# A change to a kernel

A Trainium2 kernel in raw Bass. Each change is traced through the code before it is run; then its result is given, and at the end why.

## The inputs

From the reference program:

~~~python
D_MODEL = 1024
BATCH = 1
SEQ = 256
DEPTH = 2
D_RNN = 1408
RNN_BLOCKS = 16
RNN_BW = D_RNN // RNN_BLOCKS
CONV_WIDTH = 4
LRU_C = 8.0
N_HEADS = 16
HEAD_DIM = 64
N_KV_GROUPS = 4
HEADS_PER_GROUP = N_HEADS // N_KV_GROUPS
CMP_BLOCK = 32
CMP_STRIDE = 16
CMP_HIDDEN = 256
SEL_BLOCK = 64
N_SEL = 16
WINDOW = 512
Q_BLOCK = 128
SEL_Q_BLOCK = 32
FORCE_SCORE = 1.0e4
ROPE_THETA = 10000.0
NSA_IN = N_HEADS * HEAD_DIM + 6 * N_KV_GROUPS * HEAD_DIM + 3 * N_HEADS
D_FF = 3584
N_EXPERTS = 8
TOP_K = 2
RMS_EPS = 1e-6
kernel_name = "hybrid_rglru_nsa_moe_trunk"
_drawn_inputs = setup_inputs
def setup_inputs(seed: int = 0) -> dict:
    key = jax.random.key(seed)
    ks = iter(jax.random.split(key, 40))
    n_a = (DEPTH + 1) // 2
    n_b = DEPTH // 2
    f32 = jnp.float32
    def nrm(shape, fan_in):
        return jax.random.normal(next(ks), shape, f32) * (fan_in ** -0.5)
    def small(shape, s=0.02):
        return jax.random.normal(next(ks), shape, f32) * s
    u = jax.random.uniform(next(ks), (n_a, D_RNN), f32, minval=0.9, maxval=0.999)
    s = u ** (1.0 / LRU_C)
    lam = jnp.log(s) - jnp.log1p(-s)
    return {
        "x": jax.random.normal(next(ks), (BATCH, SEQ, D_MODEL), f32),
        "norm_mix": 1.0 + small((DEPTH, D_MODEL), 0.05),
        "norm_ffn": 1.0 + small((DEPTH, D_MODEL), 0.05),
        "norm_final": 1.0 + small((D_MODEL,), 0.05),
        "lru_w_in": nrm((n_a, D_MODEL, 2 * D_RNN), D_MODEL),
        "lru_b_in": small((n_a, 2 * D_RNN)),
        "lru_conv_w": nrm((n_a, CONV_WIDTH, D_RNN), CONV_WIDTH),
        "lru_conv_b": small((n_a, D_RNN)),
        "lru_w_a": nrm((n_a, RNN_BLOCKS, RNN_BW, RNN_BW), RNN_BW),
        "lru_b_a": small((n_a, D_RNN), 0.1),
        "lru_w_i": nrm((n_a, RNN_BLOCKS, RNN_BW, RNN_BW), RNN_BW),
        "lru_b_i": small((n_a, D_RNN), 0.1),
        "lru_lambda": lam,
        "lru_w_out": nrm((n_a, D_RNN, D_MODEL), D_RNN),
        "lru_b_out": small((n_a, D_MODEL)),
        "nsa_w_in": nrm((n_b, D_MODEL, NSA_IN), D_MODEL),
        "nsa_cmp_pe": small((n_b, 2, CMP_BLOCK, HEAD_DIM), 0.1),
        "nsa_cmp_w1": nrm((n_b, 2, CMP_BLOCK * HEAD_DIM, CMP_HIDDEN), CMP_BLOCK * HEAD_DIM),
        "nsa_cmp_w2": nrm((n_b, 2, CMP_HIDDEN, HEAD_DIM), CMP_HIDDEN),
        "nsa_w_out": nrm((n_b, N_HEADS * HEAD_DIM, D_MODEL), N_HEADS * HEAD_DIM),
        "ffn_w_gate": nrm((n_a, D_MODEL, D_FF), D_MODEL),
        "ffn_w_up": nrm((n_a, D_MODEL, D_FF), D_MODEL),
        "ffn_w_down": nrm((n_a, D_FF, D_MODEL), D_FF),
        "moe_w_router": nrm((n_b, D_MODEL, N_EXPERTS), D_MODEL),
        "moe_w_gate": nrm((n_b, N_EXPERTS, D_MODEL, D_FF), D_MODEL),
        "moe_w_up": nrm((n_b, N_EXPERTS, D_MODEL, D_FF), D_MODEL),
        "moe_w_down": nrm((n_b, N_EXPERTS, D_FF, D_MODEL), D_FF),
    }
def setup_inputs(seed=0):
    import zlib
    import numpy as np
    out = dict(_drawn_inputs(seed))
    spreads = {}
    factors = {}
    for name, (base, spread) in spreads.items():
        noise = np.random.default_rng([zlib.crc32(name.encode()), seed]).standard_normal(out[name].shape)
        drawn = base * np.exp(spread * noise) if base else spread * noise
        out[name] = __import__('jax').numpy.asarray(drawn.astype(out[name].dtype))
    for name, factor in factors.items():
        out[name] = (out[name] * factor).astype(out[name].dtype)
    return out
~~~

## The kernel

This version passes the check below. Parts that the changes do not touch are left out, as marked.

~~~python
from contextlib import ExitStack
import concourse.bass as bass
from concourse import mybir
F32 = mybir.dt.float32
F32R = mybir.dt.float32r
BF16 = mybir.dt.bfloat16
U32 = mybir.dt.uint32
I32 = mybir.dt.int32
ALU = mybir.AluOpType
ACT = mybir.ActivationFunctionType
AX = mybir.AxisListType.X
P = 128
D = 1024
KD = D // P
S = 256
TB = S // P
RNN = 1408
RT = RNN // P
# ... lines 19 to 21 left out
FF = 3584
NCH = FF // P
E = 8
CAP = 96
MAXOV = 5
H, G, HP, DH = 16, 4, 4, 64
# ... lines 28 to 36 left out
NS = 7
SW = 3072
TURN = 2 * NS
HALF = NCH // TURN
SLOT_TURNS = NCH // NS
# ... lines 42 to 55 left out
LRU_ORDER = [("lru", 0), ("lru", 1), ("lru", 2), ("lru", 3)] + [("bd", i) for i in range(BD_ITEMS)] + \
            [("lru", 4), ("lru", 5), ("lru", 6), ("lru", 7)] + [("lout", i) for i in range(4)]
NSA_ORDER = [("qkv", i) for i in range(NIN)] + [("cmp", i) for i in range(3)] + [("nout", i) for i in range(3)]
STATIC_SLOTS = 5
SLOT = {it: n % STATIC_SLOTS for order in (LRU_ORDER, NSA_ORDER) for n, it in enumerate(order)}
SLOT.update({(kind, c): c % NS for kind in ("ffn", "moe") for c in range(NCH)})
SPLITS = [("lru", i) for i in range(8)] + [("lout", i) for i in range(4)] + [("ffn", c) for c in range(NCH)] + \
         [("qkv", i) for i in range(NIN)] + [("nout", i) for i in range(3)] + [("moe", 0), ("moe", 1)]
SPLIT = {it: q for q, it in enumerate(SPLITS)}
Q_LOUT, Q_FFN, Q_QKV, Q_NOUT, Q_MOE = [SPLIT[(kind, 0)] for kind in ("lout", "ffn", "qkv", "nout", "moe")]
AHEAD = 2
RAW = [("bd", i) for i in range(BD_ITEMS)] + [("cmp", i) for i in range(3)]
def nth_load(kind, i):
    loads = LRU_ORDER + [("ffn", c) for c in range(NCH)] + NSA_ORDER + [("moe", c) for c in range(NCH)]
    n = loads.index((kind, i))
    return sum(1 for it in loads[:n + 1] if SLOT[it] == SLOT[(kind, i)])
def predecessor(kind, i):
    loads = LRU_ORDER + [("ffn", c) for c in range(NCH)] + NSA_ORDER + [("moe", c) for c in range(NS)]
    n = loads.index((kind, i))
    before = [it for it in loads[:n] if SLOT[it] == SLOT[(kind, i)]]
    return before[-1] if before else None
def build(nc, x, consts, params, rows, w_lru, w_bd, w_lout, w_ffn, w_qkv, w_cmp, w_nout, w_moe, out):
    with ExitStack() as ctx:
        def sb(name, shape, dt=F32):
            return ctx.enter_context(nc.sbuf_tensor(name, shape, dt))
        ring = sb("ring", [P, NS * SW])
        wh = sb("wh", [P, 2, SW], F32R)
        wl = sb("wl", [P, 2, SW], F32R)
        work = sb("work", [P, 7168])
        xs = sb("xs", [P, TB, D])
# ... lines 86 to 90 left out
        row = sb("row", [P, 2, D])
# ... lines 92 to 95 left out
        act_g = ah[:, 0:2, :]
        hid = ah[:, 2:4, :]
        hidh = sb("hidh", [P, 2, S], F32R)
        hidl = sb("hidl", [P, 2, S], F32R)
        rt = sb("rt", [P, 360])
        ovt = sb("ovt", [P, 8], I32)
        topi = sb("topi", [P, TB, 8], U32)
        ps = ctx.enter_context(nc.psum_tensor("ps", [P, 8, 512], F32))
# ... lines 104 to 107 left out
        def ring_slot(s):
            return ring[:, s * SW:(s + 1) * SW]
        def item(kind, i):
            return ring_slot(SLOT[(kind, i)])
# ... lines 112 to 116 left out
        th_t = by_tile(ring_slot(5)[:, 0:RT * S])
        u_t = by_tile(ring_slot(6)[:, 0:RT * S])
        xr_t = [arena[:, 260 * i:260 * i + CONV - 1 + S] for i in range(2)]
        groups = ((0, 8), (8, RT))
# ... lines 121 to 171 left out
        def sem(name):
            return ctx.enter_context(nc.semaphore(name))
        class on:
# ... lines 175 to 177 left out
            wh_done = sem("wh_done")
            wl_done = sem("wl_done")
            wh2_done = sem("wh2_done")
            wl2_done = sem("wl2_done")
            used = sem("used")
# ... lines 183 to 201 left out
            th_read = sem("th_read")
            a_done = sem("a_done")
            u_done = sem("u_done")
            sqrt_done = sem("sqrt_done")
            sqrt_used = sem("sqrt_used")
# ... lines 207 to 213 left out
            bias_done = sem("bias_done")
            x_done = sem("x_done")
            gu_ready = sem("gu_ready")
            silu_done = sem("silu_done")
            hid_ready = sem("hid_ready")
            hidT_ps = sem("hidT_ps")
            hh_done = sem("hh_done")
            hl_done = sem("hl_done")
# ... lines 222 to 262 left out
            ov_ready = sem("ov_ready")
# ... lines 264 to 272 left out
            comb_done = sem("comb_done")
            dve_step = sem("dve_step")
        landed = [ctx.enter_context(nc.semaphore(f"landed{s}")) for s in range(NS)]
        row_in = [ctx.enter_context(nc.semaphore(f"row_in{i}")) for i in range(2)]
        block = ctx.enter_context(nc.Block())
        def weights(eng, kind, i):
            eng.wait_ge(landed[SLOT[(kind, i)]], 16 * nth_load(kind, i))
        @block.sync
        def _(sp):
# ... lines 282 to 293 stand in the diff
            sp.dma_start(con[:, :], consts).then_inc(on.const_in, 16)
            sp.dma_start(row[:, 0, :], rows[0:1, :].to_broadcast([P, D])).then_inc(row_in[0], 16)
            sp.dma_start(par[:, :], params).then_inc(on.const_in, 16)
            for n, (kind, i) in enumerate(LRU_ORDER):
                load(kind, i)
                if n == 3:
                    sp.dma_start(row[:, 1, :], rows[1:2, :].to_broadcast([P, D])).then_inc(row_in[1], 16)
            for c in range(NS):
# ... lines 302 to 307 stand in the diff
                    sp.dma_start(ring_slot(c), w_ffn[bass.ds(turn * NS + c, 1)].rearrange("a p n -> p (a n)")
                                 ).then_inc(landed[c], 16)
            for kind, i in NSA_ORDER:
                load(kind, i)
            for c in (0, 1, 3, 4, 5, 6, 2):
# ... lines 313 to 318 stand in the diff
                    sp.dma_start(ring_slot(c), w_moe[bass.ds(turn * NS + c, 1)].rearrange("a p n -> p (a n)")
                                 ).then_inc(landed[c], 16)
            sp.wait_ge(on.ov_ready, 1)
# ... lines 322 to 328 stand in the diff
                with sp.Fori(0, further) as k:
                    e = sp.value_load(ovt[0:1, bass.ds(k + 1, 1)], min_val=0, max_val=E - 1)
                    after = sp.value_load(ovt[0:1, bass.ds(k + 2, 1)], min_val=0, max_val=E - 1)
                    for c in range(AHEAD, NCH + AHEAD):
                        s = c % NS
                        chunk = e * NCH + c if c < NCH else after * NCH + (c - NCH)
                        sp.wait_ge(on.wl2_done, k * NCH + (Q_MOE + E * NCH + c - NS + 1))
                        sp.dma_start(ring_slot(s), w_moe[bass.ds(chunk, 1)].rearrange("a p n -> p (a n)")
                                     ).then_inc(landed[s], 16)
        @block.tensor
        def _(pe):
# ... lines 340 to 345 left out
            def flip(o, a, n=P):
                return nc.tensor.transpose(o, a, ident[0:n, 0:n])
            def piece(q, i):
                if i < 2:
                    pe.wait_ge(on.wl_done, 2 * q + i + 1)
                else:
                    pe.wait_ge(on.wl2_done, q + 1)
# ... lines 353 to 371 left out
            def lru_tile(t, bank):
# ... lines 373 to 376 left out
                for k in range(KD):
                    first, last = mm3(ps[:, bank, 0:S], wv[:, k, :], lv[:, k, :], hTh[:, k, :], hTl[:, k, :],
                                      k == 0, k == KD - 1)
                    if k == 0 and t and t % 3 == 0:
                        first.then_inc(on.used, 1)
# ... lines 382 to 406 left out
            for j in range(RT):
                if j >= 4:
                    pe.wait_ge(on.gate_done, j - 3)
                lru_tile(RT + j, j % 4).then_inc(on.gate_ps, 1)
            for k in range(RT):
# ... lines 412 to 415 left out
                for b in range(TB):
                    for h in range(2):
# ... lines 418 to 421 left out
                        if b == h == 0 and k % 3 == 0:
                            first.then_inc(on.used, 1)
                last.then_inc(on.y_used, 1)
            mm(ps[:, 0, 0:512], zer[:, 0:P], zer[:, :]).then_inc(on.used, 1)
# ... lines 426 to 428 left out
            def dense_gate_up(par_, split_at):
                pe.wait_ge(on.wl_done, split_at)
# ... lines 431 to 435 left out
                last.then_inc(on.gu_ready, 1)
            def dense_down(par_, split_at):
                pe.wait_ge(on.wl2_done, split_at)
# ... lines 439 to 444 left out
                last.then_inc(on.used, 1)
            dense_gate_up(0, 2 * (Q_FFN + 1))
            with pe.Fori(0, NCH // 4 - 1) as r:
                for c in range(1, 5):
                    dense_gate_up(c % 2, r * 8 + 2 * (Q_FFN + c + 1))
                    pe.wait_ge(on.hl_done, r * 4 + c)
                    dense_down((c - 1) % 2, r * 4 + (Q_FFN + c))
            for c in range(NCH - 3, NCH):
                dense_gate_up(c % 2, 2 * (Q_FFN + c + 1))
                pe.wait_ge(on.hl_done, c)
                dense_down((c - 1) % 2, Q_FFN + c)
            pe.wait_ge(on.hl_done, NCH)
            dense_down(1, Q_FFN + NCH)
            norm_transposes(2)
            def project(g):
                q = Q_QKV + g
                n = CG if g < NIN - 1 else QKV - CG * (NIN - 1)
                for b in range(TB):
# ... lines 463 to 468 left out
                    for k in range(KD):
# ... lines 470 to 475 left out
                        if g and b == k == 0:
                            first.then_inc(on.used, 1)
# ... lines 478 to 498 left out
            def compress(w):
                pe.wait_ge(on.flat_done, 2 * (w + 1))
                for i in range(16):
# ... lines 502 to 506 left out
                    if t == 0:
                        last.then_inc(on.used, 1)
# ... lines 509 to 623 left out
            for k in range(KD):
# ... lines 625 to 635 left out
                if k % 3 == 2 or k == KD - 1:
                    last.then_inc(on.used, 1)
# ... lines 638 to 656 left out
            def expert_gate_up(par_, split_at):
                for k in range(KD):
                    if k in (0, 4):
                        pe.wait_ge(on.wl_done, split_at + k // 4)
                    _, last = mm3(ps[0:CAP, par_, 0:2 * P], xeh[:, k, :], xel[:, k, :],
                                  wh[:, par_, k * 2 * P:(k + 1) * 2 * P], wl[:, par_, k * 2 * P:(k + 1) * 2 * P],
                                  k == 0, k == KD - 1)
# ... lines 664 to 670 stand in the diff
                for h in range(2):
                    c = 2 * D + h * 512
                    _, last = mm3(ps[0:CAP, 2 + h, :], hidh[:, par_, 0:CAP], hidl[:, par_, 0:CAP],
# ... lines 674 to 680 stand in the diff
                    expert_down((c - 1) % 2, more + (NCH + c), more + (Q_MOE + c))
                    hidden_transpose(c % 2, more + (NCH + c + 1))
                with pe.Fori(0, NCH // 4 - 1) as r:
                    for c in range(1, 5):
                        step(c, p * NCH + r * 4, p * (2 * NCH) + r * 8)
# ... lines 686 to 691 stand in the diff
                expert_gate_up(0, p * (2 * NCH) + (2 * (Q_MOE + NCH) + 1))
                pe.wait_ge(on.selw_ready, p + 1)
                for b in range(TB):
                    last = flip(ps[0:CAP, 1, b * P:(b + 1) * P], selw[:, b, :])
                last.then_inc(on.wT_ps, 1)
                pe.wait_ge(on.y_ready, p + 1)
                open_banks((2, 3), 512, CAP)
                pe.wait_ge(on.wT_ready, p + 1)
                for b in range(TB):
                    bank = 6 - 2 * b
                    for h in range(2):
                        last = mm(ps[:, bank + h, :], selwT[0:CAP, b * P:(b + 1) * P],
                                  y_t[0:CAP, h * 512:(h + 1) * 512])
                    last.then_inc(on.comb_ps, 1)
# ... lines 706 to 712 left out
            pe.wait_ge(on.ov_ready, 1)
            further = pe.value_load(ovt[0:1, 0:1], min_val=0, max_val=MAXOV)
            with pe.If(further > 0):
                with pe.Fori(E, further + E) as p:
                    expert_pass(p)
        @block.scalar
        def _(act):
            def high(q, i):
                kind, n = SPLITS[q]
                weights(act, kind, n)
                if q >= 2:
                    act.wait_ge(on.used, q - 1)
                c = slice(i * D, (i + 1) * D)
                nc.scalar.copy(wh[:, q % 2, c], item(kind, n)[:, c]
                               ).then_inc(on.wh_done if i < 2 else on.wh2_done, 1)
# ... lines 728 to 734 stand in the diff
                for b in range(TB):
                    if n == 0:
                        act.wait_ge(on.x_in, 16)
                    elif n < 4:
                        act.wait_ge(on.x_done, 4 * (n - 1) + 2 * b + 2)
                    nc.scalar.activation(hn[:, b, :], xs[:, b, :], ACT.Square,
                                         accum_out=stat[:, b:b + 1]).then_inc(on.norm_sq, 1)
                for b in range(TB):
                    act.wait_ge(on.norm_ms, TB * n + b + 1)
                    nc.scalar.activation(stat[:, 4 + b:5 + b], stat[:, 2 + b:3 + b], ACT.Sqrt
                                         ).then_inc(on.norm_rms, 1)
                for q, i in between:
                    high(q, i)
                if n < 3:
                    for i in range(4):
                        b, q = divmod(i, 2)
                        act.wait_ge(on.norm_tr, 4 * n + i + 1)
                        nc.scalar.copy(hTh[:, 4 * q:4 * q + 4, b * P:(b + 1) * P],
                                       ps[:, i, :].rearrange("p (k t) -> p k t", k=4)
                                       ).then_inc(on.norm_hTa, 1)
                elif n == 3:
                    for b in range(TB):
                        act.wait_ge(on.norm_tr, 4 * n + 2 * b + 1)
# ... lines 758 to 766 stand in the diff
            load_row(0, 2)
            for j in range(RT):
                high((j + 3) // 3, (j + 3) % 3)
                act.wait_ge(on.xr_ps, j + 1)
                if j >= 2:
                    act.wait_ge(on.conv_done, j - 1)
# ... lines 773 to 778 stand in the diff
                nc.scalar.activation(a_tile(j), ps[:, 4 + j % 4, 0:S], ACT.Sigmoid,
                                     bias=par[:, W_BA + j:W_BA + j + 1]).then_inc(on.r_done, 1)
                nc.scalar.activation(u_t[:, j, :], ps[:, 4 + j % 4, S:2 * S], ACT.Sigmoid,
                                     bias=par[:, W_BI + j:W_BI + j + 1]).then_inc(on.ig_done, 1)
# ... lines 783 to 794 stand in the diff
                    act.wait_ge(on.y_used, k - 1)
                nc.scalar.copy(hidh[:, k % 2, :], xc_t[:, k, :]).then_inc(on.yh_done, 1)
            for j in range(RT):
                t = j + 15
                if t < 24:
                    high(t // 3, t % 3)
                if j >= 9:
                    high(Q_LOUT, j - 9)
# ... lines 803 to 811 stand in the diff
                if k + 2 < RT:
                    y_high(k + 2)
            high_item(Q_FFN)
            norm_part(1, [(Q_FFN + 1, 0), (Q_FFN + 1, 1)])
            act.wait_ge(on.norm_hn, 4)
            load_row(0, 4)
            def copy_high(slot, par_, i):
                c = slice(i * D, (i + 1) * D)
                nc.scalar.copy(wh[:, par_, c], ring_slot(slot)[:, c]).then_inc(on.wh_done if i < 2 else on.wh2_done, 1)
            with act.Fori(0, HALF) as turn:
                for c in range(TURN):
                    s1, s2 = (c + 1) % NS, (c + 2) % NS
                    act.wait_ge(on.gu_ready, turn * TURN + (c + 1))
                    nc.scalar.activation(act_g[:, c % 2, :], ps[:, c % 2, 0:S], ACT.Silu).then_inc(on.silu_done, 1)
                    act.wait_ge(landed[s2], turn * 32 + 16 * (nth_load("ffn", s2) + (c + 2) // NS))
                    copy_high(s2, c % 2, 0)
                    act.wait_ge(on.hid_ready, turn * TURN + (c + 1))
                    nc.scalar.copy(hidh[:, c % 2, :], hid[:, c % 2, :]).then_inc(on.hh_done, 1)
                    copy_high(s2, c % 2, 1)
                    act.wait_ge(on.used, turn * TURN + (Q_FFN + c))
# ... lines 832 to 835 left out
            for g in range(NIN):
                if g:
                    high_item(Q_QKV + 1 + g)
                for b in range(TB):
                    o = ps[:, (2 * g + b) % 4, :]
                    if g == 2:
                        act.wait_ge(on.qkv_ps, TB * g + b + 1)
                        nc.scalar.copy(vc_t[:, b, :], o[:, 0:256])
                        nc.scalar.copy(v_t[:, b, 0:128], o[:, 256:384]).then_inc(on.v_done, 1)
                    elif g == 3:
                        act.wait_ge(on.qkv_ps, TB * g + b + 1)
                        nc.scalar.copy(v_t[:, b, 128:512], o[:, 0:384]).then_inc(on.v_done, 1)
# ... lines 848 to 911 left out
            norm_part(3, [(Q_MOE + 1, 0), (Q_MOE + 1, 1)])
            act.wait_ge(on.top_diff, 1)
            nc.scalar.activation(ev, dv, ACT.Exp).then_inc(on.top_exp, 1)
            def gathered_high(n):
# ... lines 916 to 941 stand in the diff
            further = act.value_load(ovt[0:1, 0:1], min_val=0, max_val=MAXOV)
            with act.If(further > 0):
                with act.Fori(E, further + E) as p:
                    expert_pass(p)
            act.wait_ge(on.comb_done, further * TB + (E * TB + 1))
            norm_part(4)
            for b in range(TB):
                act.wait_ge(on.norm_hn, 4 * TB + b + 1)
                act.dma_start(out[0, b * P:(b + 1) * P, :], hn[:, b, :]).then_inc(on.out_done, 16)
# ... lines 951 to 963 stand in the diff
            steps = [0]
            def then(ins):
# ... lines 966 to 968 left out
            def less(o, a, high_part):
                return v.tensor_tensor(o, a, high_part.bitcast(F32), ALU.subtract)
# ... lines 971 to 983 stand in the diff
                    dve.wait_ge(on.norm_sq, TB * n + b + 1)
                    v.tensor_scalar(stat[:, 2 + b:3 + b], stat[:, b:b + 1], 1.0 / D, EPS, ALU.mult, ALU.add
                                    ).then_inc(on.norm_ms, 1)
                dve.wait_ge(row_in[buf], 16 * loads)
                for b in range(TB):
                    dve.wait_ge(on.norm_rms, TB * n + b + 1)
                    then(v.reciprocal(stat[:, 6 + b:7 + b], stat[:, 4 + b:5 + b]))
                    v.scalar_tensor_tensor(hn[:, b, :], xs[:, b, :], stat[:, 6 + b:7 + b], row[:, buf, :],
                                           ALU.mult, ALU.mult).then_inc(on.norm_hn, 1)
                for q, i in between:
                    low(q, i)
                if n < 3:
                    for i in range(4):
                        b, q = divmod(i, 2)
                        dve.wait_ge(on.norm_hTa, 4 * n + i + 1)
                        c = slice(b * P, (b + 1) * P)
                        less(hTl[:, 4 * q:4 * q + 4, c], ps[:, i, :].rearrange("p (k t) -> p k t", k=4),
                             hTh[:, 4 * q:4 * q + 4, c]).then_inc(on.norm_hTv, 1)
                elif n == 3:
                    for b in range(TB):
                        dve.wait_ge(on.norm_tr, 4 * n + 2 * b + 2)
                        v.tensor_copy(hT3[:, 4:8, b * P:(b + 1) * P],
                                      ps[:, 1 + 2 * b, :].rearrange("p (k t) -> p k t", k=4)
                                      ).then_inc(on.norm_hTv, 1)
                for q, i in behind:
                    low(q, i)
            def residual(bank, n):
                for b in range(TB):
                    for h in range(2):
                        o = xs[:, b, h * 512:(h + 1) * 512]
                        v.tensor_tensor(o, o, ps[:, bank + 2 * b + h, :], ALU.add).then_inc(on.x_done, 1)
                dve.wait_ge(on.x_done, n)
            v.memset(zer[:, :], 0.0)
            v.memset(stat[:, 8:9], 0.0)
# ... lines 1018 to 1024 stand in the diff
            v.tensor_tensor(lam_t[0], lam, lam_t[2], ALU.max).then_inc(on.lam_abs, 1)
            def convolve(j):
                dve.wait_ge(on.xr_sb, j + 1)
                then(v.tensor_scalar(xc_t[:, j, :], xr_t[j % 2][:, 0:S], par[:, W_CW + j:W_CW + j + 1],
                                     par[:, W_CB + j:W_CB + j + 1], ALU.mult, ALU.add))
                for k in range(1, CONV):
                    c = W_CW + k * RT + j
                    ins = v.scalar_tensor_tensor(xc_t[:, j, :], xr_t[j % 2][:, k:k + S], par[:, c:c + 1],
                                                 xc_t[:, j, :], ALU.mult, ALU.add)
# ... lines 1034 to 1043 stand in the diff
            then(v.tensor_tensor(lam_t[1], lam_t[1], lam_t[3], ALU.mult))
            then(v.tensor_tensor(lam_t[3], lam_t[1], lam_t[1], ALU.mult))
            then(v.tensor_scalar(lam_t[4], lam_t[3], 1.0 / 17, None, ALU.mult))
            for k in range(15, 1, -2):
                then(v.scalar_tensor_tensor(lam_t[4], lam_t[4], 1.0 / k, lam_t[3], ALU.add, ALU.mult))
            then(v.scalar_tensor_tensor(lam_t[4], lam_t[4], 1.0, lam_t[1], ALU.add, ALU.mult))
# ... lines 1050 to 1059 stand in the diff
                dve.wait_ge(on.a_done, j1)
                dve.wait_ge(on.u_done, j1)
                th, u, a = th_t[:, j0:j1, :], u_t[:, j0:j1, :], a_t[group][:, 0:j1 - j0, :]
                then(v.scalar_tensor_tensor(th, a, 1.0, th, ALU.add, ALU.mult))
                then(v.memset(th[:, :, 0:1], 1.0))
                v.tensor_tensor(u, u, th, ALU.mult).then_inc(on.sqrt_used, 1)
            for j in range(RT):
                dve.wait_ge(on.ig_done, j + 1)
                v.tensor_tensor(u_t[:, j, :], u_t[:, j, :], xc_t[:, j, :], ALU.mult).then_inc(on.u_done, 1)
                dve.wait_ge(on.th_done, j + 1)
                v.tensor_scalar(a_tile(j), th_t[:, j, :], 1.0, None, ALU.add).then_inc(on.th_read, 1)
# ... lines 1071 to 1079 stand in the diff
                v.tensor_tensor(xc_t[:, k, :], xc_t[:, k, :], gate_t[:, k, :], ALU.mult).then_inc(on.y_done, 1)
                dve.wait_ge(on.yh_done, k + 1)
# ... lines 1082 to 1096 stand in the diff
                if k + 2 < RT:
                    y_tile(k + 2)
# ... lines 1099 to 1114 stand in the diff
                                    ).then_inc(on.hid_ready, 1)
                    subtract_low(s2, c % 2, 0, at + (2 * (Q_FFN + c + 2) + 1))
# ... lines 1117 to 1130 stand in the diff
                    dve.wait_ge(on.qkv_ps, TB * g + b + 1)
                    nh = 6 if g < 6 else 4
# ... lines 1133 to 1180 left out
            def scores_max(u):
                b, n = divmod(u, KD)
                keys = P * (b + 1)
                bank = 2 * ((u + 1) % 2)
                dve.wait_ge(on.s_ps, u + 1)
                sc = ps[:, bank:bank + 2, 0:2 * keys].rearrange("p f (r k) -> p f r k", r=2)
                diag = sc[:, :, :, keys - P:keys]
                then(v.tensor_tensor(diag, diag, causal.unsqueeze(1).unsqueeze(1).to_broadcast([P, 2, 2, P]), ALU.add))
                v.tensor_reduce(mx[u % 2].rearrange("p (f r) -> p f r", f=2), sc, AX, ALU.max, negate=True
                                ).then_inc(on.s_max, 1)
# ... lines 1191 to 1248 left out
            then(v.tensor_reduce(csum_v, pc, AX, ALU.add))
            then(v.tensor_scalar(csum, csum, 1e-30, None, ALU.max))
            then(v.reciprocal(csum, csum))
            then(v.tensor_tensor(csum_v, csum_v, gates[:, :, 0, :], ALU.mult))
# ... lines 1253 to 1262 stand in the diff
            output_low(3)
            low_item(Q_NOUT + 2)
            low_item(Q_MOE)
            dve.wait_ge(on.used, Q_MOE)
# ... lines 1267 to 1275 left out
            v.tensor_tensor(dv, m8[:, :, 1], m8[:, :, 0], ALU.subtract).then_inc(on.top_diff, 1)
# ... lines 1277 to 1280 left out
            v.tensor_tensor(asg, oh1, oh2, ALU.add).then_inc(on.asg_done, 1)
# ... lines 1282 to 1319 left out
            for b in range(TB):
                for table in (posp, wp):
                    then(v.tensor_tensor(prod, ohk, table[:, b, 0:E].unsqueeze(1).to_broadcast([P, MAXOV, E]),
                                         ALU.mult))
                    then(v.tensor_reduce(table[:, b, E:MAXP], prod, AX, ALU.add))
                then(v.tensor_tensor(posp[:, b, E:MAXP], posp[:, b, E:MAXP], off, ALU.subtract))
            then(v.tensor_scalar(ek, ek, float(E - 1), None, ALU.min))
            v.tensor_copy(ovt[:, 0:1], cum[:, E - 1:E]).then_inc(on.comb_done, 1)
# ... lines 1328 to 1354 stand in the diff
                    xv = xs[:, b, :].rearrange("p (i n) -> p i n", i=2)
                    v.tensor_tensor(xv, xv, ps[:, bank:bank + 2, :], ALU.add).then_inc(on.comb_done, 1)
            def gathered_low(n):
                dve.wait_ge(on.xeh_done, n)
# ... lines 1359 to 1364 stand in the diff
            with dve.If(further > 0):
                with dve.Fori(E, further + E) as p:
                    expert_pass(p)
            dve.wait_ge(on.comb_done, further * TB + (E * TB + 1))
# ... lines 1369 to 1397 left out
def lay_out(a):
    import numpy as np
    f = np.float32
    def cols(v):
# ... lines 1402 to 1434 left out
    moe = chunks(a["moe_w_gate"][0], a["moe_w_up"][0], a["moe_w_down"][0])
    w = a["nsa_w_in"][0]
    ho = head_order()
    at = np.cumsum([0, H * DH] + [G * DH] * 6)
# ... lines 1439 to 1479 left out
~~~

## The check

Each version is built for the chip and then run in the instruction-level simulator with its race detector on. The run must end, and the outputs must be finite and agree with the reference within bounds. A version can fail by a data race, a semaphore race, a deadlock, NaN or inf, wrong values, a read of memory that it has not written, or a refusal by the build. The simulator fills memory that was never written with NaN and refuses most reads of bytes that still belong to an earlier tile.

## Change 1, to the kernel above

~~~diff
--- before.py
+++ after.py
@@ -282,12 +282,15 @@
             xv = x.rearrange("a (b p) d -> p (a b) d", p=P)
             sources = {"lru": w_lru, "bd": w_bd, "lout": w_lout, "ffn": w_ffn, "qkv": w_qkv, "cmp": w_cmp,
                        "nout": w_nout, "moe": w_moe}
+            def split(n):
+                sp.wait_ge(on.wl_done, 2 * n)
+                sp.wait_ge(on.wl2_done, n)
             def load(kind, i):
                 before = predecessor(kind, i)
                 if before in RAW:
                     sp.wait_ge(on.raw_used, RAW.index(before) + 1)
                 elif before:
-                    sp.wait_ge(on.wl2_done, SPLIT[before] + 1)
+                    split(SPLIT[before] + 1)
                 s = SLOT[(kind, i)]
                 sp.dma_start(ring_slot(s), sources[kind][i]).then_inc(landed[s], 16)
             sp.dma_start(xs[:, :, :], xv).then_inc(on.x_in, 16)
@@ -302,6 +305,7 @@
                 if c == STATIC_SLOTS:
                     sp.wait_ge(on.scan_done, RT)
                 load("ffn", c)
+            sp.wait_ge(on.wl_done, 2 * (Q_FFN + 1))
             with sp.Fori(1, SLOT_TURNS) as turn:
                 for c in range(NS):
                     sp.wait_ge(on.wl2_done, turn * NS + (Q_FFN + c - NS + 1))
@@ -313,6 +317,7 @@
                 if c == STATIC_SLOTS:
                     sp.wait_ge(on.ol_done, 2 * TB)
                 load("moe", c)
+            sp.wait_ge(on.wl_done, 2 * (Q_MOE + 1))
             with sp.Fori(1, E * SLOT_TURNS) as turn:
                 for c in range(NS):
                     sp.wait_ge(on.wl2_done, turn * NS + (Q_MOE + c - NS + 1))
@@ -322,7 +327,7 @@
             further = sp.value_load(ovt[0:1, 0:1], min_val=0, max_val=MAXOV)
             e0 = sp.value_load(ovt[0:1, 1:2], min_val=0, max_val=E - 1)
             for c in range(AHEAD):
-                sp.wait_ge(on.wl2_done, Q_MOE + E * NCH + c - NS + 1)
+                split(Q_MOE + E * NCH + c - NS + 1)
                 sp.dma_start(ring_slot(c), w_moe[bass.ds(e0 * NCH + c, 1)].rearrange("a p n -> p (a n)")
                              ).then_inc(landed[c], 16)
             with sp.If(further > 0):
@@ -664,7 +669,7 @@
                 last.then_inc(on.gu_ready, 1)
             def hidden_transpose(par_, hid_at):
                 pe.wait_ge(on.hid_ready, hid_at)
-                flip(ps[:, 6 + par_, 0:CAP], hid[0:CAP, par_, 0:P], CAP).then_inc(on.hidT_ps, 1)
+                flip(ps[:, par_, 2 * P:2 * P + CAP], hid[0:CAP, par_, 0:P], CAP).then_inc(on.hidT_ps, 1)
             def expert_down(par_, hid_at, split_at):
                 pe.wait_ge(on.wl2_done, split_at)
                 pe.wait_ge(on.hl_done, hid_at)
@@ -674,7 +679,6 @@
                                   wh[:, par_, c:c + 512], wl[:, par_, c:c + 512])
                 last.then_inc(on.used, 1)
             def expert_pass(p):
-                pe.wait_ge(on.comb_done, p * TB + 1)
                 hidden_transpose(0, p * NCH + (NCH + 1))
                 def step(c, more, more2):
                     expert_gate_up(c % 2, more2 + (2 * (Q_MOE + c) + 1))
@@ -686,6 +690,7 @@
                 for c in range(NCH - 3, NCH):
                     step(c, p * NCH, p * (2 * NCH))
                 pe.wait_ge(on.sel_ready, p + 2)
+                pe.wait_ge(on.comb_done, p * TB + 1)
                 gather()
                 expert_down(1, p * NCH + (NCH + NCH), p * NCH + (Q_MOE + NCH))
                 pe.wait_ge(on.xel_done, p + 2)
@@ -728,7 +733,7 @@
             def high_item(q):
                 for i in range(3):
                     high(q, i)
-            def norm_part(n, between=()):
+            def norm_part(n, between=(), behind=()):
                 if n == 0:
                     act.wait_ge(on.zero_set, 1)
                 nc.scalar.activation(stat[:, 9:10], stat[:, 8:9], ACT.Sqrt)
@@ -758,9 +763,11 @@
                         nc.scalar.copy(hT3[:, 0:4, b * P:(b + 1) * P],
                                        ps[:, 2 * b, :].rearrange("p (k t) -> p k t", k=4)
                                        ).then_inc(on.norm_hTa, 1)
+                for q, i in behind:
+                    high(q, i)
             def load_row(buf, r):
                 act.dma_start(row[:, buf, :], rows[r:r + 1, :].to_broadcast([P, D])).then_inc(row_in[buf], 16)
-            norm_part(0, [(0, i) for i in range(3)])
+            norm_part(0, (), [(0, i) for i in range(3)])
             act.wait_ge(on.lam_abs, 1)
             nc.scalar.activation(lam_t[1], lam_t[0], ACT.Exp, scale=-1.0).then_inc(on.lam_exp, 1)
             act.wait_ge(on.norm_hn, 2)
@@ -773,6 +780,10 @@
                 nc.scalar.activation(xr_t[j % 2][:, CONV - 1:], ps[:, j % 4, 0:S], ACT.Identity,
                                      bias=par[:, W_BX + j:W_BX + j + 1]).then_inc(on.xr_sb, 1)
             high(4, 2)
+            def roots(group):
+                j0, j1 = groups[group]
+                act.wait_ge(on.th_read, j1)
+                nc.scalar.activation(th_t[:, j0:j1, :], th_t[:, j0:j1, :], ACT.Sqrt).then_inc(on.sqrt_done, 1)
             act.wait_ge(on.lam_sp, 1)
             for j in range(RT):
                 act.wait_ge(on.bd_ps, j + 1)
@@ -783,12 +794,6 @@
                 act.wait_ge(on.r_done, j + 1)
                 nc.scalar.activation(th_t[:, j, :], a_tile(j), ACT.Tanh,
                                      scale=lam_t[5][:, j:j + 1]).then_inc(on.th_done, 1)
-                for j0, j1 in groups:
-                    if j + 1 == j1:
-                        act.wait_ge(on.th_read, j1)
-                        nc.scalar.activation(th_t[:, j0:j1, :], th_t[:, j0:j1, :], ACT.Sqrt).then_inc(on.sqrt_done, 1)
-            act.wait_ge(on.bias_done, 1)
-            load_row(1, 3)
             def y_high(k):
                 act.wait_ge(on.y_done, k + 1)
                 if k >= 2:
@@ -803,9 +808,14 @@
                 act.wait_ge(on.gate_ps, j + 1)
                 nc.scalar.activation(gate_t[:, j, :], ps[:, j % 4, 0:S], ACT.Gelu_apprx_tanh,
                                      bias=par[:, W_BG + j:W_BG + j + 1]).then_inc(on.gate_done, 1)
+                if j == 2:
+                    roots(0)
+                    roots(1)
                 if j in (3, 4):
                     y_high(j - 3)
             high(Q_LOUT, 2)
+            act.wait_ge(on.bias_done, 1)
+            load_row(1, 3)
             for k in range(RT):
                 if k + 3 < 12:
                     high(Q_LOUT + (k + 3) // 3, k % 3)
@@ -916,26 +926,28 @@
                 act.wait_ge(on.gathered, n)
                 nc.scalar.copy(xeh.rearrange("p (i n) t -> p i (n t)", i=2), ps[:, 4:6, 0:4 * CAP]
                                ).then_inc(on.xeh_done, 1)
+            def silu(par_, gu_at):
+                act.wait_ge(on.gu_ready, gu_at)
+                nc.scalar.activation(act_g[0:CAP, par_, 0:P], ps[0:CAP, par_, 0:P], ACT.Silu).then_inc(on.silu_done, 1)
             def expert_pass(p):
-                with act.Fori(0, HALF) as turn:
-                    for c in range(TURN):
-                        s1, s2 = (c + 1) % NS, (c + 2) % NS
-                        act.wait_ge(on.gu_ready, p * NCH + turn * TURN + (NCH + c + 1))
-                        nc.scalar.activation(act_g[0:CAP, c % 2, 0:P], ps[0:CAP, c % 2, 0:P], ACT.Silu
-                                             ).then_inc(on.silu_done, 1)
-                        act.wait_ge(landed[s2], p * (16 * SLOT_TURNS) + turn * 32
-                                    + 16 * (nth_load("moe", s2) + (c + 2) // NS))
-                        copy_high(s2, c % 2, 0)
-                        act.wait_ge(on.hidT_ps, p * NCH + turn * TURN + (c + 1))
-                        nc.scalar.copy(hidh[:, c % 2, 0:CAP], ps[:, 6 + c % 2, 0:CAP]).then_inc(on.hh_done, 1)
-                        copy_high(s2, c % 2, 1)
-                        act.wait_ge(on.used, p * NCH + turn * TURN + (Q_MOE + c))
-                        copy_high(s1, (c + 1) % 2, 2)
+                for c in range(NCH):
+                    s1, s2 = (c + 1) % NS, (c + 2) % NS
+                    if c:
+                        silu(c % 2, p * NCH + (NCH + c + 1))
+                    act.wait_ge(landed[s2], p * (16 * SLOT_TURNS) + 16 * (nth_load("moe", s2) + (c + 2) // NS))
+                    copy_high(s2, c % 2, 0)
+                    act.wait_ge(on.hidT_ps, p * NCH + (c + 1))
+                    nc.scalar.copy(hidh[:, c % 2, 0:CAP], ps[:, c % 2, 2 * P:2 * P + CAP]).then_inc(on.hh_done, 1)
+                    copy_high(s2, c % 2, 1)
+                    act.wait_ge(on.used, p * NCH + (Q_MOE + c))
+                    copy_high(s1, (c + 1) % 2, 2)
                 gathered_high(p + 2)
                 act.wait_ge(on.used, p * NCH + (Q_MOE + NCH))
                 nc.scalar.copy(y_t[0:CAP, :].rearrange("p (i n) -> p i n", i=2), ps[0:CAP, 2:4, :]
                                ).then_inc(on.y_ready, 1)
+                silu(0, p * NCH + (NCH + NCH + 1))
             gathered_high(1)
+            silu(0, NCH + 1)
             with act.Fori(0, E) as p:
                 expert_pass(p)
             act.wait_ge(on.ov_ready, 1)
@@ -951,13 +963,45 @@
             act.wait_ge(on.out_done, 16 * TB)
         @block.gpsimd
         def _(pool):
-            for w in range(2):
+            def less(s, par_):
+                cols = slice(2 * D, 3 * D)
+                nc.gpsimd.tensor_tensor(wl[:, par_, cols], ring_slot(s)[:, cols], wh[:, par_, cols].bitcast(F32),
+                                        ALU.subtract).then_inc(on.wl2_done, 1)
+            def low(q):
+                pool.wait_ge(on.wh2_done, q + 1)
+                less(SLOT[SPLITS[q]], q % 2)
+            def subtract_low(c, split_at):
+                pool.wait_ge(on.wh2_done, split_at)
+                less(c % NS, c % 2)
+            for q in range(Q_FFN + 1):
+                low(q)
+            with pool.Fori(0, HALF) as turn:
+                for c in range(TURN):
+                    subtract_low(c + 1, turn * TURN + (Q_FFN + c + 2))
+            def double(w):
                 for b in range(TB):
                     pool.wait_ge(on.v_done if w else on.rope_done, b + 1)
                     src = vc_t[:, b, :] if w else k_t[:, b, 0:G * DH]
                     nc.gpsimd.tensor_copy(twice[:, w, b, :, :, :],
                                           src.rearrange("p (g d) -> p g d", g=G).unsqueeze(2)
                                           .to_broadcast([P, G, 2, DH])).then_inc(on.twice_done, 1)
+            for q in range(Q_QKV + 1, Q_MOE + 1):
+                low(q)
+                if q == Q_QKV + 2:
+                    double(0)
+                elif q == Q_QKV + 4:
+                    double(1)
+            def expert_pass(p):
+                with pool.Fori(0, HALF) as turn:
+                    for c in range(TURN):
+                        subtract_low(c + 1, p * NCH + turn * TURN + (Q_MOE + c + 2))
+            with pool.Fori(0, E) as p:
+                expert_pass(p)
+            pool.wait_ge(on.ov_ready, 1)
+            further = pool.value_load(ovt[0:1, 0:1], min_val=0, max_val=MAXOV)
+            with pool.If(further > 0):
+                with pool.Fori(E, further + E) as p:
+                    expert_pass(p)
         @block.vector
         def _(dve):
             v = nc.vector
@@ -971,13 +1015,10 @@
             def low(q, i):
                 if i < 2:
                     dve.wait_ge(on.wh_done, 2 * q + i + 1)
-                else:
-                    dve.wait_ge(on.wh2_done, q + 1)
-                c = slice(i * D, (i + 1) * D)
-                less(wl[:, q % 2, c], item(*SPLITS[q])[:, c], wh[:, q % 2, c]
-                     ).then_inc(on.wl_done if i < 2 else on.wl2_done, 1)
+                    c = slice(i * D, (i + 1) * D)
+                    less(wl[:, q % 2, c], item(*SPLITS[q])[:, c], wh[:, q % 2, c]).then_inc(on.wl_done, 1)
             def low_item(q):
-                for i in range(3):
+                for i in range(2):
                     low(q, i)
             def norm_part(n, buf, loads, between=(), behind=()):
                 for b in range(TB):
@@ -1018,7 +1059,7 @@
             for i in range(2):
                 last = v.memset(xr_t[i][:, 0:CONV - 1], 0.0)
             last.then_inc(on.zero_set, 1)
-            norm_part(0, 0, 1, [(0, i) for i in range(3)])
+            norm_part(0, 0, 1, (), [(0, 0), (0, 1)])
             lam = par[:, W_LAM:W_LAM + RT]
             dve.wait_ge(on.const_in, 32)
             then(v.tensor_scalar(lam_t[2], lam, -1.0, None, ALU.mult))
@@ -1034,10 +1075,6 @@
                     if k < CONV - 1:
                         then(ins)
                 ins.then_inc(on.conv_done, 1)
-            for j in range(RT):
-                low((j + 3) // 3, (j + 3) % 3)
-                convolve(j)
-            low(4, 2)
             dve.wait_ge(on.lam_exp, 1)
             then(v.tensor_scalar(lam_t[3], lam_t[1], 2.0, None, ALU.add))
             then(v.reciprocal(lam_t[3], lam_t[3]))
@@ -1050,10 +1087,9 @@
             then(v.tensor_scalar(lam_t[2], lam_t[2], 0.0, None, ALU.max))
             then(v.scalar_tensor_tensor(lam_t[5], lam_t[4], 2.0, lam_t[2], ALU.mult, ALU.add))
             v.tensor_scalar(lam_t[5], lam_t[5], LRU_C / 2, None, ALU.mult).then_inc(on.lam_sp, 1)
-            dve.wait_ge(row_in[1], 16)
-            for b in range(TB):
-                last = v.tensor_tensor(xs[:, b, :], xs[:, b, :], row[:, 1, :], ALU.add)
-            last.then_inc(on.bias_done, 1)
+            for j in range(RT):
+                low((j + 3) // 3, (j + 3) % 3)
+                convolve(j)
             def input_terms(group):
                 j0, j1 = groups[group]
                 dve.wait_ge(on.sqrt_done, group + 1)
@@ -1071,9 +1107,10 @@
                 dve.wait_ge(on.th_read, j + 1)
                 then(v.reciprocal(a_tile(j), a_tile(j)))
                 v.tensor_scalar(a_tile(j), a_tile(j), 2.0, -1.0, ALU.mult, ALU.add).then_inc(on.a_done, 1)
+            low(5, 0)
+            low(5, 1)
             input_terms(0)
-            input_terms(1)
-            dve.wait_ge(on.sqrt_used, 2)
+            dve.wait_ge(on.sqrt_used, 1)
             def y_tile(k):
                 dve.wait_ge(on.scan_done, k + 1)
                 dve.wait_ge(on.gate_done, k + 1)
@@ -1082,15 +1119,21 @@
                 less(hidl[:, k % 2, :], xc_t[:, k, :], hidh[:, k % 2, :]).then_inc(on.yl_done, 1)
             for j in range(RT):
                 t = j + 15
-                if t < 24:
+                if 2 <= j and t < 24:
                     low(t // 3, t % 3)
                 if j >= 9:
                     low(Q_LOUT, j - 9)
+                if j == 6:
+                    input_terms(1)
+                    dve.wait_ge(on.sqrt_used, 2)
                 v.tensor_tensor_scan(xc_t[:, j, :], a_tile(j), u_t[:, j, :], 0.0, ALU.mult, ALU.add
                                      ).then_inc(on.scan_done, 1)
                 if j in (3, 4):
                     y_tile(j - 3)
-            low(Q_LOUT, 2)
+            dve.wait_ge(row_in[1], 16)
+            for b in range(TB):
+                last = v.tensor_tensor(xs[:, b, :], xs[:, b, :], row[:, 1, :], ALU.add)
+            last.then_inc(on.bias_done, 1)
             for k in range(RT):
                 if k + 3 < 12:
                     low(Q_LOUT + (k + 3) // 3, k % 3)
@@ -1099,16 +1142,16 @@
             low(Q_FFN, 0)
             low(Q_FFN, 1)
             dve.wait_ge(on.y_used, RT)
+            dve.wait_ge(on.bias_done, 1)
             residual(4, 4)
-            norm_part(1, 0, 2, (), [(Q_FFN + 1, 0), (Q_FFN + 1, 1), (Q_FFN, 2)])
+            norm_part(1, 0, 2, (), [(Q_FFN + 1, 0), (Q_FFN + 1, 1)])
             def subtract_low(slot, par_, i, split_at):
-                dve.wait_ge(on.wh_done if i < 2 else on.wh2_done, split_at)
+                dve.wait_ge(on.wh_done, split_at)
                 c = slice(i * D, (i + 1) * D)
-                less(wl[:, par_, c], ring_slot(slot)[:, c], wh[:, par_, c]
-                     ).then_inc(on.wl_done if i < 2 else on.wl2_done, 1)
+                less(wl[:, par_, c], ring_slot(slot)[:, c], wh[:, par_, c]).then_inc(on.wl_done, 1)
             with dve.Fori(0, HALF) as turn:
                 for c in range(TURN):
-                    s1, s2 = (c + 1) % NS, (c + 2) % NS
+                    s2 = (c + 2) % NS
                     at = turn * (2 * TURN)
                     dve.wait_ge(on.silu_done, turn * TURN + (c + 1))
                     v.tensor_tensor(hid[:, c % 2, :], act_g[:, c % 2, :], ps[:, c % 2, S:2 * S], ALU.mult
@@ -1117,14 +1160,12 @@
                     dve.wait_ge(on.hh_done, turn * TURN + (c + 1))
                     less(hidl[:, c % 2, :], hid[:, c % 2, :], hidh[:, c % 2, :]).then_inc(on.hl_done, 1)
                     subtract_low(s2, c % 2, 1, at + (2 * (Q_FFN + c + 2) + 2))
-                    subtract_low(s1, (c + 1) % 2, 2, turn * TURN + (Q_FFN + c + 2))
             dve.wait_ge(on.used, Q_QKV)
             residual(4, 8)
             v.memset(vbd, 0.0)
             v.memset(kcT, 0.0)
             v.memset(hid_v, 0.0).then_inc(on.zero_set, 1)
             norm_part(2, 1, 2)
-            low(Q_QKV + 1, 2)
             ropes = [0]
             def rotate(g):
                 for b in range(TB):
@@ -1253,10 +1294,10 @@
             v.tensor_tensor(pc, pc, csum_v.unsqueeze(3).to_broadcast([P, TB, H, NC]), ALU.mult
                             ).then_inc(on.pc_done, 1)
             for u in range(TB * KD):
+                if u and u + 2 < TB * KD:
+                    scores_max(u + 2)
                 if u and u + 1 < TB * KD:
                     normalise(u + 1)
-                if u and u + 2 < TB * KD:
-                    scores_max(u + 2)
                 evacuate(u)
                 if u and u % 4 == 0:
                     output_low(u // 4 - 1)
@@ -1328,27 +1369,27 @@
             v.tensor_copy(ovt[:, 1 + MAXOV:2 + MAXOV], ek[:, 0:1])
             v.tensor_copy(ovt[:, 1:1 + MAXOV], ek).then_inc(on.ov_ready, 1)
             dve.wait_ge(on.ov_ready, 1)
+            def hidden(par_, silu_at):
+                dve.wait_ge(on.silu_done, silu_at)
+                v.tensor_tensor(hid[0:CAP, par_, 0:P], act_g[0:CAP, par_, 0:P], ps[0:CAP, par_, P:2 * P],
+                                ALU.mult).then_inc(on.hid_ready, 1)
             def expert_pass(p):
                 dve.wait_ge(on.gathered, p + 1)
                 select(p + 1)
                 select_weighted(p)
-                with dve.Fori(0, HALF) as turn:
-                    for c in range(TURN):
-                        s1, s2 = (c + 1) % NS, (c + 2) % NS
-                        at = p * (2 * NCH) + turn * (2 * TURN)
-                        n = p * NCH + turn * TURN + (NCH + c + 1)
-                        dve.wait_ge(on.silu_done, n)
-                        v.tensor_tensor(hid[0:CAP, c % 2, 0:P], act_g[0:CAP, c % 2, 0:P], ps[0:CAP, c % 2, P:2 * P],
-                                        ALU.mult).then_inc(on.hid_ready, 1)
-                        subtract_low(s2, c % 2, 0, at + (2 * (Q_MOE + c + 2) + 1))
-                        dve.wait_ge(on.hh_done, n)
-                        less(hidl[:, c % 2, 0:CAP], ps[:, 6 + c % 2, 0:CAP], hidh[:, c % 2, 0:CAP]
-                             ).then_inc(on.hl_done, 1)
-                        subtract_low(s2, c % 2, 1, at + (2 * (Q_MOE + c + 2) + 2))
-                        subtract_low(s1, (c + 1) % 2, 2, p * NCH + turn * TURN + (Q_MOE + c + 2))
+                for c in range(NCH):
+                    if c:
+                        hidden(c % 2, p * NCH + (NCH + c + 1))
+                    s2 = (c + 2) % NS
+                    subtract_low(s2, c % 2, 0, p * (2 * NCH) + (2 * (Q_MOE + c + 2) + 1))
+                    dve.wait_ge(on.hh_done, p * NCH + (NCH + c + 1))
+                    less(hidl[:, c % 2, 0:CAP], ps[:, c % 2, 2 * P:2 * P + CAP], hidh[:, c % 2, 0:CAP]
+                         ).then_inc(on.hl_done, 1)
+                    subtract_low(s2, c % 2, 1, p * (2 * NCH) + (2 * (Q_MOE + c + 2) + 2))
                 gathered_low(p + 2)
                 dve.wait_ge(on.wT_ps, p + 1)
                 v.tensor_copy(selwT[0:CAP, :], ps[0:CAP, 1, 0:S]).then_inc(on.wT_ready, 1)
+                hidden(0, p * NCH + (NCH + NCH + 1))
                 for b in range(TB):
                     bank = 6 - 2 * b
                     dve.wait_ge(on.comb_ps, p * TB + (b + 1))
@@ -1359,6 +1400,7 @@
                 less(xel.rearrange("p (i n) t -> p i (n t)", i=2), ps[:, 4:6, 0:4 * CAP],
                      xeh.rearrange("p (i n) t -> p i (n t)", i=2)).then_inc(on.xel_done, 1)
             gathered_low(1)
+            hidden(0, NCH + 1)
             with dve.Fori(0, E) as p:
                 expert_pass(p)
             further = dve.value_load(ovt[0:1, 0:1], min_val=0, max_val=MAXOV)
~~~

### Trace

1. The hunks, in order.
- SP: `load` and the AHEAD loads wait through `split(n)` on `wl_done` 2n and `wl2_done` n. One `wl_done` wait goes before each of the ffn and moe loops.
- PE: `hidden_transpose` moves from bank 6+par_ to bank par_, columns 256..351. The `comb_done` wait moves from the pass start to before `gather()`.
- ACT: `norm_part` gains `behind`. Item 0 copies come later. The group Sqrt becomes `roots`, called at gate j == 2. The `bias_done` wait and `load_row(1, 3)` move after the gate loop. `expert_pass` is unrolled, and silu(0) of the next pass is hoisted to the pass end.
- Pool: takes every third-part subtraction (`wl2_done`), with the `twice` copies in between.
- DVE: keeps parts 0 and 1. Lambda work precedes the convolutions, low(5,0/1) precede input_terms(0), input_terms(1) moves to scan j == 6, bias comes after the scans, `scores_max(u+2)` precedes `normalise(u+1)`, and `hidden(0)` is hoisted.

2. Does Pool cover every item exactly once? LRU holds 8 items and lout 4, so Q_FFN = 12 and Q_QKV = 40. CG is not printed; 3072/8 = 384 fits the printed slices, giving NIN = 7 and Q_MOE = 50. `range(Q_FFN + 1)` covers 0..12. The loop over 2 turns of 14 waits `wh2_done` from 14 (chunk 1, slot 1, parity 1) to 14+12+13+2 = 41 (chunk 28, slot 0, parity 0), which is qkv item 0 at `SLOT` 0. Then 41..50 follow, then each pass covers chunks 1..28 with waits 52..79 for p = 0. Items 51 and up are contiguous. DVE's part-2 increments are all gone: `low` ignores i = 2 and its loops drop the s1 calls. `wl2_done` has one producer.

3. Is the Pool instruction legal, and are its bytes ready? Both inputs and the output are SBUF, columns 2048..3071 of a 3072-wide slot, and PSUM is untouched. Input bytes: ACT waited `landed` before the copy that raises `wh2_done`. Each Q7 core stays in its own partitions. The Trainium skill does not say how GpSimd writes float32r; DVE wrote the same tensor, and fp32 arithmetic is what the value needs.

4. Can Pool overwrite wl that PE still reads, or ACT overwrite wh that Pool still reads? For item q ACT's part 2 waits `used` q-1, in the loop `Q_FFN + c` for chunk c+1, so PE has left item q-2. PE entered that part only after `wl2_done`, so Pool's read of the old wh is over as well. Both directions close.

5. Can SP reload a slot whose parts 0 and 1 DVE still reads? The loop waits only on `wl2_done`, now Pool's. Turn 1, c = 0: value 13, and the new `wl_done` wait of 26 covers chunk 0. At c = 1, value 14 needs `wh2_done` 14, which ACT gives after `hid_ready` 1. DVE issues that multiply after low(13,0) and low(13,1). VectorE is strict FIFO, so those reads are finished. Middle trip, chunk c+1: part 2 follows `hid_ready` c+1, and DVE's iteration c-1 subtracted chunk c+1 earlier. The chain holds.

6. The same question in the expert loop. ACT's part 2 of chunk c+1 follows `hidT_ps` c+1, whose transpose waits for `hidden(c)`. For c = 0 of pass p+1, `hidden(0)` sits at the pass end, after iteration 27's subtraction of slot 29 % 7 = 1, the next chunk 1. For the first pass, `hidden(0, NCH + 1)` stands after norm_part(3); its DVE call is left out. ACT's copy list there is `(Q_MOE + 1, 0), (Q_MOE + 1, 1)`. The extra-pass loads rest on the same chain, with `split` covering the first two.

7. Deadlock in the recurrent stage? DVE low(5,0) needs ACT's high(5,0), which waits `used` 4. That is raised by tile 12, gate j = 1, needing only items up to 4. `roots` waits `th_read` 8 and 11, both given before low(5,0). input_terms(0) waits for ACT at j = 2, which needs `gate_ps` 3 (tile 13, part (4,1)). Scan j = 3 needs high(6,0), `used` 5, tile 15, part (5,0): already subtracted. At j = 6, high(7,0) needs `used` 6, tile 18, whose `gate_done` 4 is met. `sqrt_done` 2 was given at j = 2.

8. Are the scans fed? Scans 0..5 use group 0 after `sqrt_used` 1. Group 1 begins at 8 and is finished at j = 6. Slots 5 and 6 are reloaded only after `scan_done` 11. The placement of gate_t is left out; the gate writes were already unordered with input_terms.

9. Bias: DVE adds row 1 after the scans, and ACT waits `bias_done` after high(8,2), which needs `used` 7 (tile 21), so nothing circular arises. Row 1 is refilled only after that. `residual(4, 4)` waits `bias_done` before touching xs. The lambda chain waits `lam_exp`, which ACT gives after item 0's copies; DVE's low(0,0/1) need only those.

10. Pool's `double(0)` blocks after item 42. PE's project(0..2) need items 40..42, already subtracted. `rope_done` 2 should come from g = 0, the first 256 key columns; the rotate lines are left out. `double(1)` after item 44 needs `v_done` 2, from g == 2. No cycle is visible.

11. Bank reuse for the hidden transpose. Step c runs gate_up(c) in bank c%2, down(c-1), transpose(c). The transpose waits for `hid_ready`, which follows silu and the multiply, so both readers have left the bank. ACT reads columns 256..351 after `hidT_ps`, DVE after `hh_done`. gate_up(c+2) returns to the bank after down(c), which waited `hl_done` for c. Its k == 0 matmul clears the has_written bits, as the Trainium skill's PSUM page states for `first_mm`. Gate sums are complete before the transpose, so nothing open is cleared.

12. Pass boundary. gate_up(0) takes bank 0 after down(26) waited for hidT 26. The selw flips take bank 1 after down(27) waited for its `hl_done`. DVE copies selwT and PE waits `wT_ready` before its next bank 1 write. Transpose(0) waits `hid_ready` p*28+57-28 = p*28+29, DVE's hoisted `hidden(0)`.

13. `comb_done` starts at 1, and p*2+1 means all residuals of earlier passes are read. Banks 6 and 7 are no longer touched before the combine, and `gather()` on 4 and 5 comes after the wait.

14. Counts and waits of the hoists: ACT issues silu(0) after `y_ready`; PE's gate_up(0) needs `xel_done` p+2 and its two `wl_done` counts, which DVE gives before its own `hidden(0)`. Silu totals go 29, then 30..56, then 57. The unrolled `landed` wait, c = 14: 16*(nth+2) equals the old turn*32 at c = 0.

15. `scores_max(u+2)` now waits `s_ps` u+3 before `normalise(u+1)`. If PE issued scores u+2 behind a product needing normalise(u+1), it would hang. PE's attention lines are left out, so this stays open. The mx[u%2] reuse matches the bank reuse of unit u.

16. Weighing: no printed line yields a certain fault. The riskiest new access is SP's reload under Pool's `wl2_done`, closed by DVE's hid multiply following its subtractions and by the added `wl_done` waits. The remaining risk is a hang from the score reorder. The forecast is a pass.

Verdict before the run: it passes the check (chance of passing: 80 in 100).

### Result

The version failed with a data race.

~~~text
RaceCondition: Single-core race (core 0)
WRITE(wh) without proper synchronization with prior op READ(wh) which is Pool instruction #13, but this WRITE is only synchronized with Pool instructions through #12.
Prior Instruction I-5789 :  PL TensorTensor wait:S[wh2_done]>=8 out=[dt.float32r@wl_set+5120:[[6144, 128], [1, 1024]]] in=[dt.float32@ring_set+2048:[[21504, 128], [1, 1024]], dt.float32@wh_set+5120:[[6144, 128], [1, 1024]]] op=AluOpType.subtract  update:S[wl2_done]++1
Current Instruction I-4270 : ACT TensorCopy wait:S[used]>=8 out=[dt.float32r@wh_set+5120:[[6144, 128], [1, 1024]]] in=[dt.float32@ring_set+8192:[[21504, 128], [1, 1024]]]  update:S[wh2_done]++1
~~~

## Trying a fix

The ACT write waits `used` 8, so q is 9: part 2 of wh parity 1, from slot 2. The Pool read waits `wh2_done` 8, so q is 7, same bytes. `used` 8 is raised at lout k = 0. The 22 lru tiles end at tile 21, part 0 of item 7, so PE never waits for its part 2. DVE's queue used to cover that gap; moving part 2 to `low(q)` on Pool opened it. A repair must order ACT's part 2 after Pool's item q-2. Item 11 has the same slip: lout ends at k = 10, part 1, and ACT's part 2 of item 13 waits only `used` 12. Item 49 also lacks a part 2 product, but `landed` of slot 2 follows `wl2_done` 50. ACT waits suit, being at the overwrites.

~~~diff
--- before.py
+++ after.py
@@ -728,4 +728,6 @@
                 if q >= 2:
                     act.wait_ge(on.used, q - 1)
+                    if i == 2:
+                        act.wait_ge(on.wl2_done, q - 1)
                 c = slice(i * D, (i + 1) * D)
                 nc.scalar.copy(wh[:, q % 2, c], item(kind, n)[:, c]
@@ -829,4 +831,5 @@
                 c = slice(i * D, (i + 1) * D)
                 nc.scalar.copy(wh[:, par_, c], ring_slot(slot)[:, c]).then_inc(on.wh_done if i < 2 else on.wh2_done, 1)
+            act.wait_ge(on.wl2_done, Q_FFN)
             with act.Fori(0, HALF) as turn:
                 for c in range(TURN):
~~~

`wl2_done` q-1 means Pool finished item q-2, whose bytes part 2 of item q replaces; value 12 before the dense loop covers item 11. Pool needs only ACT copies issued earlier, so neither wait closes a cycle there, and later increments follow the counted ones in Pool's order. For items whose part 2 PE uses, `used` already implied it. What remains is a fault hidden behind this one: the score reorder, or the moved gate and root work, which rest on left-out lines. Chance of passing: 72 in 100.

The patched version passed the check.

The run confirms that the two `wl2_done` waits together close the race and bring no deadlock; the patched version was not run on a chip. They order ACT's copy after Pool's read, so the patch cures the fault and keeps the part 2 work on Pool. ACT gives up only running ahead of Pool there. The wait before the dense loop was not tested alone. That PE skips item 7's part 2 wait rests on left-out lines. The sentence that Pool needs only ACT copies issued earlier holds up to the dense loop. Later Pool also waits for `rope_done` and `v_done`; there `used` should already imply the added wait, which rests on left-out PE lines.

## Why change 1 failed

A consumer's count covers another engine's read only where the counted work is ordered after that read, by a wait for the read's result or for something ordered after it, such as a later result of the same in-order queue. PE's `used` says nothing about parts that no product uses, unless PE had waited for something ordered after their read, such as a later result of the same in-order queue. Before the change, DVE did `low(7, 2)` ahead of `low(8, 0)` in its FIFO queue, so PE's wait for item 8 likely covered the padding as well; the `piece` waits of those loops are left out.

The rule is the message's. On a chip the engines are independent too, but the bytes Pool might spoil are wl padding that no tile in the printed loops uses and that Pool's next item of the same parity overwrites. Likely only the checker objects (not run).

The trace in hindsight. Step 4 asked the right question and closed it wrongly with "PE entered that part only after `wl2_done`, so Pool's read of the old wh is over as well". That assumes PE uses all three parts of every item. The copy loops cover 24 parts by `t < 24` for 22 tiles, the output loop has 11 steps for 12 parts, and the `nout` items offer 9 parts to `KD` = 8 steps.

Step 2 checked that each item had one producer, but not whether every increment had a consumer on PE. Listing which matmul raises `used` 8, 12 and 50, and what it waited for, would have shown three padding parts among the part 2 pieces that moved to Pool. Two were left open; the third is closed by the load of `("moe", 2)`, which waits for `split(50)` before ACT's `landed` wait on slot 2 can pass.

Step 15's open doubt about a hang did not come true: the patched version keeps that reorder. Step 16 built on step 4 when it named SP's reload as the riskiest access and a hang as the remaining risk; the race was between ACT's copy into `wh` and Pool's read.

To carry over. When part of an engine's work moves to another engine, recheck every wait that covered it through the old engine's queue order. Look especially at padding pieces that the consumer never waits for, since a consumer's "used" count says nothing about them unless the consumer had waited for something ordered after their read, such as a later result of the same in-order queue.
